# Full-height score matmuls for attention and retention through a zero-padded stationary buffer filled by GpSimd

A Trainium2 kernel in raw Bass, reviewed for correctness before it was run.

## The reference

~~~python
import jax, jax.numpy as jnp
from jax import lax
import numpy as np
D_MODEL = 1024
BATCH = 1
SEQ = 512
DEPTH = 2
GRID_W = 64
CTX_LEN = 256
HEAD_DIM = 64
GROUP_W = D_MODEL // 4
A_HEADS = GROUP_W // HEAD_DIM
A_KV = A_HEADS // 2
B_HEADS = GROUP_W // HEAD_DIM
B_KV = B_HEADS // 2
F_CH = 64
F_GROUPS = GROUP_W // F_CH
R_HEADS = GROUP_W // HEAD_DIM
MIX_W = 4 * GROUP_W
Q_BLOCK = 128
WINDOW = 128
RET_CHUNK = 128
ROPE_THETA = 10000.0
FF_DIM = -(-8 * D_MODEL // (3 * 256)) * 256
ALPHA = (2.0 * DEPTH) ** 0.25
BETA = (8.0 * DEPTH) ** -0.25
NORM_EPS = 1e-6
NEG_INF = -1e30
F32 = jnp.float32
SPLITS = (A_HEADS * HEAD_DIM, A_KV * HEAD_DIM, A_KV * HEAD_DIM,
          B_HEADS * HEAD_DIM, B_KV * HEAD_DIM, B_KV * HEAD_DIM,
          F_GROUPS * F_CH,
          GROUP_W, GROUP_W, GROUP_W, GROUP_W)
SPLIT_IDX = tuple(int(i) for i in np.cumsum(SPLITS)[:-1])
IN_W = sum(SPLITS)
kernel_name = 'hybrid_parallel_group_dit_block'
def layer_norm(x, w=None, b=None):
    xf = x.astype(F32)
    mu = jnp.mean(xf, -1, keepdims=True)
    var = jnp.mean(jnp.square(xf - mu), -1, keepdims=True)
    y = (xf - mu) * lax.rsqrt(var + NORM_EPS)
    if w is not None:
        y = y * w.astype(F32) + b.astype(F32)
    return y.astype(x.dtype)
def rms_norm(x, w):
    xf = x.astype(F32)
    y = xf * lax.rsqrt(jnp.mean(jnp.square(xf), -1, keepdims=True) + NORM_EPS) * w.astype(F32)
    return y.astype(x.dtype)
def modulate(x, shift, scale):
    return layer_norm(x) * (1.0 + scale) + shift
def post_norm(x, y, w, b):
    return layer_norm(ALPHA * x + y, w, b)
def heads(t):
    return t.reshape(t.shape[:-1] + (t.shape[-1] // HEAD_DIM, HEAD_DIM))
def group_q(q, n_kv):
    return q.reshape(q.shape[:2] + (n_kv, q.shape[2] // n_kv, q.shape[3]))
def rope_tables(pos, n_freq):
    inv = ROPE_THETA ** (-jnp.arange(n_freq, dtype=F32) / n_freq)
    ang = pos[:, None] * inv[None, :]
    return jnp.cos(ang), jnp.sin(ang)
def rotate(x, cos, sin):
    f = cos.shape[-1]
    c = cos[None, :, None, :].astype(x.dtype)
    s = sin[None, :, None, :].astype(x.dtype)
    x1, x2 = x[..., :f], x[..., f:]
    return jnp.concatenate([x1 * c - x2 * s, x2 * c + x1 * s], -1)
def rope_2d(x, tab):
    cos_r, sin_r, cos_c, sin_c = tab
    h = x.shape[-1] // 2
    return jnp.concatenate([rotate(x[..., :h], cos_r, sin_r), rotate(x[..., h:], cos_c, sin_c)], -1)
def gqa_attend(q, k, v, sink):
    s = jnp.einsum('bqkgd,bskd->bkgqs', q, k).astype(F32) * (q.shape[-1] ** -0.5)
    if sink is not None:
        snk = jnp.broadcast_to(sink.astype(F32)[None, :, :, None, None], s.shape[:-1] + (1,))
        p = jax.nn.softmax(jnp.concatenate([s, snk], -1), axis=-1)[..., :-1]
    else:
        p = jax.nn.softmax(s, axis=-1)
    o = jnp.einsum('bkgqs,bskd->bqkgd', p.astype(v.dtype), v)
    return o.reshape(o.shape[:2] + (-1,))
def global_attention(q, k, v):
    B, S, KV, G, d = q.shape
    nb = S // Q_BLOCK
    qb = jnp.moveaxis(q.reshape(B, nb, Q_BLOCK, KV, G, d), 1, 0)
    o = lax.map(lambda blk: gqa_attend(blk, k, v, None), qb)
    return jnp.moveaxis(o, 0, 1).reshape(B, S, -1)
def window_attention(q, k, v, k_c, v_c, sink):
    B, S, KV, G, d = q.shape
    nb = S // Q_BLOCK
    w3 = 3 * Q_BLOCK
    lc = k_c.shape[1]
    qb = q.reshape(B, nb, Q_BLOCK, KV, G, d)
    def band(t):
        tp = jnp.pad(t, ((0, 0), (Q_BLOCK, Q_BLOCK), (0, 0), (0, 0))).reshape(B, nb + 2, Q_BLOCK, KV, d)
        return jnp.concatenate([tp[:, :-2], tp[:, 1:-1], tp[:, 2:]], axis=2)
    kw, vw = band(k), band(v)
    scale = d ** -0.5
    s_loc = jnp.einsum('bnqkgd,bnskd->bnkgqs', qb, kw).astype(F32) * scale
    blk = jnp.arange(nb, dtype=jnp.int32)[:, None]
    qpos = blk * Q_BLOCK + jnp.arange(Q_BLOCK, dtype=jnp.int32)[None, :]
    kpos = (blk - 1) * Q_BLOCK + jnp.arange(w3, dtype=jnp.int32)[None, :]
    kp = kpos[:, None, :]
    valid = (jnp.abs(kp - qpos[:, :, None]) <= WINDOW) & (kp >= 0) & (kp < S)
    s_loc = jnp.where(valid[None, :, None, None], s_loc, NEG_INF)
    s_ctx = jnp.einsum('bnqkgd,bskd->bnkgqs', qb, k_c).astype(F32) * scale
    s_snk = jnp.broadcast_to(sink.astype(F32)[None, None, :, :, None, None], s_loc.shape[:-1] + (1,))
    p = jax.nn.softmax(jnp.concatenate([s_loc, s_ctx, s_snk], -1), axis=-1)
    p_loc = p[..., :w3].astype(v.dtype)
    p_ctx = p[..., w3:w3 + lc].astype(v.dtype)
    o = (jnp.einsum('bnkgqs,bnskd->bnqkgd', p_loc, vw)
         + jnp.einsum('bnkgqs,bskd->bnqkgd', p_ctx, v_c))
    return o.reshape(B, S, -1)
def fourier_mix(u, f_mix):
    B, L, _ = u.shape
    ug = u.astype(F32).reshape(B, L, F_GROUPS, F_CH)
    z = jnp.fft.fft2(ug, axes=(1, 3), norm='ortho').real.astype(u.dtype)
    return jnp.einsum('blgc,gce->blge', z, f_mix).reshape(B, L, -1)
def retention_scan(q, k, v, log_g, state0):
    Bn, L, H, _ = q.shape
    n = L // RET_CHUNK
    def chunks(t):
        return t.reshape(Bn, n, RET_CHUNK, H, t.shape[-1]).transpose(1, 0, 3, 2, 4)
    idx = jnp.arange(RET_CHUNK, dtype=F32)
    diff = idx[:, None] - idx[None, :]
    decay_in = jnp.where(diff >= 0, jnp.exp(log_g[:, None, None] * jnp.maximum(diff, 0.0)), 0.0)
    xi = jnp.exp(log_g[:, None] * (idx + 1.0))[None, :, :, None]
    zeta = jnp.exp(log_g[:, None] * (RET_CHUNK - 1.0 - idx))[None, :, :, None]
    g_chunk = jnp.exp(log_g * RET_CHUNK)[None, :, None, None]
    def step(state, blk):
        qi, ki, vi = blk
        inner = jnp.einsum('bhqd,bhsd->bhqs', qi, ki) * decay_in
        o = jnp.einsum('bhqs,bhsv->bhqv', inner, vi) + jnp.einsum('bhqd,bhdv->bhqv', qi, state) * xi
        state = state * g_chunk + jnp.einsum('bhsd,bhsv->bhdv', ki * zeta, vi)
        return state, o
    state, o = lax.scan(step, state0, (chunks(q), chunks(k), chunks(v)))
    return o.transpose(1, 0, 3, 2, 4).reshape(Bn, L, H, v.shape[-1]), state
def retention_state(k, v, log_g):
    L = k.shape[1]
    w = jnp.exp(log_g[:, None] * (L - 1.0 - jnp.arange(L, dtype=F32))[None, :])
    return jnp.einsum('blhd,blhv,hl->bhdv', k, v, w)
def bidir_retention(ql, kl, vl, qc, kc, vc, log_g, need_ctx):
    Bn, _, H, dk = ql.shape
    zeros = jnp.zeros((Bn, H, dk, vl.shape[-1]), F32)
    o_l = 0.0
    o_c = 0.0
    for direction in range(2):
        f = (lambda t: t[:, ::-1]) if direction == 1 else (lambda t: t)
        lg = log_g[direction]
        if need_ctx:
            oc, s_ctx = retention_scan(f(qc), f(kc), f(vc), lg, zeros)
            o_c = o_c + f(oc)
        else:
            s_ctx = retention_state(f(kc), f(vc), lg)
        ol, _ = retention_scan(f(ql), f(kl), f(vl), lg, s_ctx)
        o_l = o_l + f(ol)
    return o_l, (o_c if need_ctx else None)
def retention_out(o, g, gn_w):
    mu = jnp.mean(o, -1, keepdims=True)
    var = jnp.mean(jnp.square(o - mu), -1, keepdims=True)
    on = ((o - mu) * lax.rsqrt(var + NORM_EPS)).reshape(o.shape[:2] + (-1,)) * gn_w.astype(F32)
    return (jax.nn.silu(g.astype(F32)) * on).astype(g.dtype)
def swiglu(h, w_gu, w_dn):
    g, u = jnp.split(h @ w_gu, 2, axis=-1)
    return (jax.nn.silu(g) * u) @ w_dn
def mixer(hl, hc, w_in, a_qn, a_kn, b_sink, f_mix, r_decay, r_gn, w_out, grid_tab, seq_tab, need_ctx):
    pl = jnp.split(hl @ w_in, SPLIT_IDX, axis=-1)
    pc = jnp.split(hc @ w_in, SPLIT_IDX, axis=-1)
    qa = rope_2d(rms_norm(heads(pl[0]), a_qn), grid_tab)
    ka = rope_2d(rms_norm(heads(pl[1]), a_kn), grid_tab)
    ka_c = rms_norm(heads(pc[1]), a_kn)
    va, va_c = heads(pl[2]), heads(pc[2])
    a_l = global_attention(group_q(qa, A_KV), jnp.concatenate([ka, ka_c], 1), jnp.concatenate([va, va_c], 1))
    sink = b_sink.reshape(B_KV, B_HEADS // B_KV)
    qb = rope_2d(heads(pl[3]), grid_tab)
    kb = rope_2d(heads(pl[4]), grid_tab)
    kb_c, vb, vb_c = heads(pc[4]), heads(pl[5]), heads(pc[5])
    b_l = window_attention(group_q(qb, B_KV), kb, vb, kb_c, vb_c, sink)
    f_l = fourier_mix(pl[6], f_mix)
    log_g = jax.nn.log_sigmoid(r_decay.astype(F32))
    cos_t, sin_t = seq_tab
    kscale = HEAD_DIM ** -0.5
    qr = rotate(heads(pl[7]), cos_t, sin_t).astype(F32)
    kr = rotate(heads(pl[8]), cos_t, sin_t).astype(F32) * kscale
    o_l, o_c = bidir_retention(qr, kr, heads(pl[9]).astype(F32),
                               heads(pc[7]).astype(F32), heads(pc[8]).astype(F32) * kscale,
                               heads(pc[9]).astype(F32), log_g, need_ctx)
    r_l = retention_out(o_l, pl[10], r_gn)
    y_l = jnp.concatenate([a_l, b_l, f_l, r_l], -1) @ w_out
    if not need_ctx:
        return y_l, None
    a_c = gqa_attend(group_q(rms_norm(heads(pc[0]), a_qn), A_KV), ka_c, va_c, None)
    b_c = gqa_attend(group_q(heads(pc[3]), B_KV), kb_c, vb_c, sink)
    f_c = fourier_mix(pc[6], f_mix)
    r_c = retention_out(o_c, pc[10], r_gn)
    y_c = jnp.concatenate([a_c, b_c, f_c, r_c], -1) @ w_out
    return y_l, y_c
def setup_inputs(seed: int = 0) -> dict:
    key = jax.random.key(seed)
    ks = jax.random.split(key, 20)
    D = D_MODEL
    def nrm(k, shape, s):
        return jax.random.normal(k, shape, F32) * s
    gamma0 = 1.0 - 2.0 ** (-5.0 - jnp.arange(R_HEADS, dtype=F32))
    decay_logit = jnp.log(gamma0 / (1.0 - gamma0))
    return {
        'x': nrm(ks[0], (BATCH, SEQ, D), 1.0),
        'c': nrm(ks[1], (BATCH, D), 1.0),
        'ctx': nrm(ks[2], (BATCH, CTX_LEN, D), 1.0),
        'c_ctx': nrm(ks[3], (D,), 1.0),
        'w_mod': nrm(ks[4], (DEPTH, D, 6 * D), 0.5 * D ** -0.5),
        'b_mod': nrm(ks[5], (DEPTH, 6 * D), 0.02),
        'w_in': nrm(ks[6], (DEPTH, D, IN_W), D ** -0.5),
        'a_q_norm': 1.0 + nrm(ks[7], (DEPTH, HEAD_DIM), 0.02),
        'a_k_norm': 1.0 + nrm(ks[8], (DEPTH, HEAD_DIM), 0.02),
        'b_sink': nrm(ks[9], (DEPTH, B_HEADS), 0.5),
        'f_mix': nrm(ks[10], (DEPTH, F_GROUPS, F_CH, F_CH), F_CH ** -0.5),
        'r_decay': decay_logit[None, None, :] + nrm(ks[11], (DEPTH, 2, R_HEADS), 0.05),
        'r_gn_w': 1.0 + nrm(ks[12], (DEPTH, GROUP_W), 0.02),
        'w_out': nrm(ks[13], (DEPTH, MIX_W, D), BETA * MIX_W ** -0.5),
        'ln1_w': 1.0 + nrm(ks[14], (DEPTH, D), 0.02),
        'ln1_b': nrm(ks[15], (DEPTH, D), 0.02),
        'w_gate_up': nrm(ks[16], (DEPTH, D, 2 * FF_DIM), D ** -0.5),
        'w_down': nrm(ks[17], (DEPTH, FF_DIM, D), BETA * FF_DIM ** -0.5),
        'ln2_w': 1.0 + nrm(ks[18], (DEPTH, D), 0.02),
        'ln2_b': nrm(ks[19], (DEPTH, D), 0.02),
    }
def reference(x, c, ctx, c_ctx, w_mod, b_mod, w_in, a_q_norm, a_k_norm, b_sink, f_mix, r_decay,
              r_gn_w, w_out, ln1_w, ln1_b, w_gate_up, w_down, ln2_w, ln2_b):
    S = x.shape[1]
    rows = S // GRID_W
    t = jnp.arange(rows * GRID_W, dtype=jnp.int32)
    row = (t // GRID_W).astype(F32)
    col = (t % GRID_W).astype(F32)
    axis_freq = HEAD_DIM // 4
    grid_tab = rope_tables(row, axis_freq) + rope_tables(col, axis_freq)
    seq_tab = rope_tables(t.astype(F32), HEAD_DIM // 2)
    for layer in range(DEPTH):
        need_ctx = layer < DEPTH - 1
        mod_l = jax.nn.silu(c) @ w_mod[layer] + b_mod[layer]
        sh1, sc1, g1, sh2, sc2, g2 = [m[:, None, :] for m in jnp.split(mod_l, 6, axis=-1)]
        mod_c = jax.nn.silu(c_ctx) @ w_mod[layer] + b_mod[layer]
        csh1, csc1, cg1, csh2, csc2, cg2 = jnp.split(mod_c, 6, axis=-1)
        y_l, y_c = mixer(modulate(x, sh1, sc1), modulate(ctx, csh1, csc1), w_in[layer],
                         a_q_norm[layer], a_k_norm[layer], b_sink[layer], f_mix[layer], r_decay[layer],
                         r_gn_w[layer], w_out[layer], grid_tab, seq_tab, need_ctx)
        x = post_norm(x, g1 * y_l, ln1_w[layer], ln1_b[layer])
        x = post_norm(x, g2 * swiglu(modulate(x, sh2, sc2), w_gate_up[layer], w_down[layer]),
                      ln2_w[layer], ln2_b[layer])
        if need_ctx:
            ctx = post_norm(ctx, cg1 * y_c, ln1_w[layer], ln1_b[layer])
            ctx = post_norm(ctx, cg2 * swiglu(modulate(ctx, csh2, csc2), w_gate_up[layer], w_down[layer]),
                            ln2_w[layer], ln2_b[layer])
    return x
_drawn_inputs = setup_inputs
def setup_inputs(seed=0):
    import zlib
    import numpy as np
    out = dict(_drawn_inputs(seed))
    spreads = {}
    factors = {'ctx': 3.921,
     'c_ctx': 2.954,
     'b_mod': 5.306,
     'a_q_norm': 33.922,
     'a_k_norm': 29.09,
     'b_sink': 25.64,
     'r_gn_w': 51.831}
    for name, (base, spread) in spreads.items():
        noise = np.random.default_rng([zlib.crc32(name.encode()), seed]).standard_normal(out[name].shape)
        drawn = base * np.exp(spread * noise) if base else spread * noise
        out[name] = __import__('jax').numpy.asarray(drawn.astype(out[name].dtype))
    for name, factor in factors.items():
        out[name] = (out[name] * factor).astype(out[name].dtype)
    return out
~~~

## The kernel before

This version passed the check below.

Parts that the change does not touch are left out, as marked.

~~~python
from contextlib import ExitStack
import numpy as np
import concourse.bass as bass
from concourse import mybir
ALU = mybir.AluOpType
ACT = mybir.ActivationFunctionType
F32 = mybir.dt.float32
R32 = mybir.dt.float32r
AX = mybir.AxisListType.X
P = 128
D = 1024
DEPTH = 2
CTX, SEQ = 256, 512
TOK = CTX + SEQ
NT = TOK // P
CT = CTX // P
HD = 64
FF = 2816
FC = FF // P
HALF = FC // 2
KC = D // P
GRID_W = 64
ALPHA = (2.0 * DEPTH) ** 0.25
EPS = 1e-6
NEG = -1e30
RING = 8
LAT = list(range(CT, NT))
ALL = list(range(NT))
SEGMENTS = {"modA": [0] * 8, "win": [4] * 9, "modB": [0] * 8, "modG": [0] * 4, "wout": [4] * 4, "modC": [0] * 4,
            "gu0": [4] * HALF, "dn0": [4, 4, 3] * 2, "gu1": [4] * HALF, "dn1": [4, 4, 3] * 2}
MOD_BLOCKS = {"modA": [0, 1, 2, 3], "modB": [6, 7, 8, 9], "modG": [4, 5], "modC": [10, 11]}
# ... lines 32 to 82 left out
def build(nc, x, c, ctx_in, c_ctx, w_mod, b_mod, w_in, a_q_norm, a_k_norm, b_sink, f_mix, r_decay,
# ... lines 84 to 86 left out
    with stack:
# ... lines 88 to 95 left out
        X = place("resid", [P, NT, D])
# ... lines 97 to 101 left out
        PR = at[0]
        at[0] += 62720
        BR = at[0]
# ... lines 105 to 108 left out
        k_ret = place("k_ret", [P, 2, TOK], offset=PR + 30720)
        v_ret = place("v_ret", [P, NT, 256], offset=PR + 36864)
        gate_ret = place("gate_ret", [P, NT, 256], offset=PR + 43008)
        u_four = place("u_four", [P, 2, TOK], offset=PR + 49152)
        post = place("post", [P, 2, 512], offset=PR + 55296)
        rope_grid = place("rope_grid", [P, 4, 2, HD], offset=PR + 60160)
        pre = place("pre", [P, NT, 512], offset=BR)
        tmp1 = place("tmp1", [P, 512], offset=BR + 12288)
        tmp2 = place("tmp2", [P, 512], offset=BR + 14336)
# ... lines 118 to 125 left out
        dft_lat = place("dft_lat", [P, 4, 2, 512], offset=PR)
        o_ret = place("o_ret", [P, NT, 256], offset=PR + 16384)
        g_mat = place("g_mat", [P, 2, 256], offset=PR + 22528)
        dft_ctx = place("dft_ctx", [P, 2, 2, 256], offset=PR + 24576)
        chan = place("chan", [P, 2, P], offset=PR + 28672)
        mix_bd = place("mix_bd", [P, 2, P], offset=PR + 29696)
        y_ret = place("y_ret", [P, 2, 256], offset=PR + 30720)
        gn_w = place("gn_w", [P, 256], offset=PR + 32768)
        four_ab = place("four_ab", [P, NT, 512], offset=BR)
        hid = place("hid", [P, HALF, TOK], offset=PR)
        silu_g = place("silu_g", [P, 2, TOK], offset=PR + 33792)
        hs_hi = place("hs_hi", [P, 3, TOK], R32, offset=PR + 39936)
        hs_lo = place("hs_lo", [P, 3, TOK], R32, offset=PR + 49152)
        xn = place("xn", [P, 2, D], offset=PR + 39936)
        hbuf = place("hbuf", [P, 2, D], offset=PR + 48128)
        bc = place("bc", [P, 4, D], offset=BR)
        ident = place("ident", [P, P])
        rope_seq = place("rope_seq", [P, 4, 2, HD])
        mask = place("mask", [P, 2, P])
        mod_row = place("mod_row", [3, 2, 512])
        qk_w = place("qk_w", [P, 2, HD])
        st = place("st", [P, NT, 34])
        c_row = place("c_row", [2 * KC, P], offset=PR)
        c_silu = place("c_silu", [P, 2, KC])
        mod_col = place("mod_col", [P, 4, KC, 2])
        ssq = place("ssq", [P, NT, 6])
        rms = place("rms", [P, NT, 6])
        sink = place("sink", [P, 4])
        nsink = place("nsink", [P, 4])
        lg_raw = place("lg_raw", [P, 8])
        lg = place("lg", [P, 3, 4])
        rowmax = place("rowmax", [P, 4])
        negmax = place("negmax", [P, 4])
        expsum = place("expsum", [P, 4])
# ... lines 160 to 166 left out
        sel = place("sel", [3, 2])
        assert at[0] <= nc.sbuf_usable_end, at[0]
        ps = stack.enter_context(nc.psum_tensor("ps", [P, 8, 512], F32))
        sems = {}
        def sem(*name):
            key = "_".join(str(n) for n in name)
            if key not in sems:
                sems[key] = stack.enter_context(nc.semaphore(key))
# ... lines 175 to 181 left out
        N_CONST = 5
        def tiles_of(l):
            return ALL if l < DEPTH - 1 else LAT
        def block_tiles(l, b):
            return tiles_of(l) if b in (2, 4) else ALL
        def pre_count(l, b, n):
# ... lines 188 to 193 left out
        MOD_KEYS = [(*key, i) for key in ORDER for i in range(len(MOD_BLOCKS.get(key[1], ())))]
        MOD_OUT = {}
# ... lines 196 to 219 left out
        def hid_slot_wait(e, l, p, j):
# ... lines 221 to 224 left out
            elif p >= 2:
                e.wait_ge(ring_used, SLOT0[(l, "dn1")])
        def attn_items(l):
            items = []
            for g in "AB":
                for t in tiles_of(l):
# ... lines 231 to 234 left out
                    else:
                        keys = [0, 1] + [k for k in (t - 1, t, t + 1) if CT <= k < NT]
                    items += [(g, t, h, keys) for h in range(4)]
            return items
        def ret_items(l):
            items = []
            for h in range(4):
                items += [(h, s, True) for s in ALL]
                if l < DEPTH - 1:
                    items += [(h, s, False) for s in range(CT)]
            return items
        NORMS = [("pre", 0)] + [(l, w) for l in range(DEPTH) for w in (1, 2)]
        def signals(name, l):
            if isinstance(l, tuple):
                if l[0] == "pre":
                    return 0 if name in ("var1", "sd1", "scale1", "normed") else NT
                return len(tiles_of(l[0]))
            nt, blocks = len(tiles_of(l)), [len(block_tiles(l, b)) for b in range(5)]
            n_attn, n_ret, need_ctx = len(attn_items(l)), len(ret_items(l)), l < DEPTH - 1
            return {
                "win_acc": sum(blocks) - 5, "wout_acc": 2 * (nt - 1), "dn_acc": 4 * (nt - 1),
                "pre_ready": sum(blocks), "post_ready": sum(blocks[:4]), "qk_T": sum(blocks[:4]),
                "qk_read": sum(blocks[:4]), "ssq_ready": NT, "rms_sd": NT, "qkw_in": 32 if l == 0 else 48,
                "scores_ready": n_attn, "neg_ready": n_attn, "probs_ready": n_attn, "probs_T_done": n_attn,
                "probs_T_ready": n_attn, "probs_T2_ready": sum(len(i[3]) > 4 for i in attn_items(l)),
                "values_done": n_attn, "o_read": n_attn, "o_T": 2 * nt, "o_hi": 2 * nt, "o_T_lo": 2 * nt,
                "sink_in": 16, "lg_in": 16, "lg_exp": 1, "lg_ln": 1, "delta_in": 16,
                "ret_scores": n_ret, "decayed_ready": n_ret, "ret_values": n_ret, "o_ret_ready": 4,
                "strip_arg": 4, "strip_exp": 12, "strip_ready": 4,
                "four_in": 16 * (7 if need_ctx else 6), "gn_in": 16, "mix_zero": 1, "g_done": 1, "g_ready": 1,
                "ab_done": nt, "ab_ready": nt, "gvar": nt, "gsd": nt, "y_ret_ready": nt, "y_T": nt, "y_hi": nt,
                "y_lo": nt, "four_done": 4 if need_ctx else 2, "four_hi": 4 if need_ctx else 2,
                "four_lo": 4 if need_ctx else 2, "norm_in": 64, "silu_ready": 2 * HALF, "hid_ready": 2 * HALF,
                "hid_hi": 4 * HALF, "hid_split": 4 * HALF, "wout_read": 2 * nt, "dn_read": 4 * nt,
            }[name]
        def need(e, name, l, n):
            before = NORMS[:NORMS.index(l)] if isinstance(l, tuple) else range(l)
            e.wait_ge(sem(name), n + sum(signals(name, k) for k in before))
        block = stack.enter_context(nc.Block())
        @block.sync
        def _(sp):
            def send(u, src):
                if u >= 2:
                    unit_release_wait(sp, u - 2)
                sp.dma_start(stage[:, u % 2, 0:src[1]].rearrange(src[2], **src[3]), src[0]).then_inc(unit_in[u % 2], 16)
            def rows(w, k0, n, c0, width):
                return (w[k0 * P:(k0 + n) * P, c0:c0 + width].rearrange("(k p) c -> p k c", p=P), n * width,
                        "p (k c) -> p k c", {"k": n})
            def gu_src(l, h, f):
                return w_gate_up[l, :, h * FF:(h + 1) * FF].rearrange("(k p) c -> p k c", p=P)[:, :, bass.ds(f * P, P)]
            for l, seg in ORDER:
                u0 = UNIT0[(l, seg)]
                if seg in MOD_BLOCKS:
                    for i, b in enumerate(MOD_BLOCKS[seg]):
                        m = BLOCK0[(l, seg)] + i
                        if m >= 2:
                            sp.wait_ge(mod_out, sum(MOD_OUT[MOD_KEYS[m - 2]]))
                        sp.dma_start(mod_row[2:3, m % 2, :], b_mod[l:l + 1, b * 512:(b + 1) * 512]).then_inc(bias_row_in[m % 2], 16)
                        for h in range(2):
                            send(u0 + 2 * i + h, rows(w_mod[l], 4 * h, 4, b * 512, 512))
                elif seg == "win":
                    for b in range(4):
                        for h in range(2):
                            send(u0 + 2 * b + h, rows(w_in[l], 4 * h, 4, b * 512, 512))
                    send(u0 + 8, rows(w_in[l], 0, 8, 2048, 256))
                elif seg == "wout":
                    for i in range(4):
                        send(u0 + i, rows(w_out[l], 4 * (i % 2), 4, (i // 2) * 512, 512))
                elif seg[:2] == "gu":
                    f0 = HALF * int(seg[2])
                    dst = [stage[:, q, :].rearrange("p (k g c) -> p k g c", k=KC, g=2) for q in range(2)]
                    def send_gu(e, f):
                        for h in range(2):
# ... lines 308 to 314 left out
                            send_gu(e, i * 2 + (f0 + e))
                    unit_release_wait(sp, u0 + HALF - 3)
                    send_gu(HALF - 1, f0 + HALF - 1)
                else:
                    f0 = HALF * int(seg[2])
                    for i in range(6):
                        k0 = f0 + 4 * (i % 3)
                        send(u0 + i, rows(w_down[l], k0, SEGMENTS[seg][i], (i // 3) * 512, 512))
            for n, t in enumerate(LAT):
                sp.wait_ge(sem("x_ready"), n + 1)
                sp.dma_start(out[0, (t - CT) * P:(t - CT + 1) * P, :], X[:, t, :]).then_inc(sem("out_sent"), 16)
            sp.wait_ge(sem("out_sent"), 16 * len(LAT))
        @block.gpsimd
        def _(pool):
            def split(g, par, j, n_hi):
                nc.gpsimd.tensor_copy(ring_hi[:, g % RING, :], stage[:, par, j * 512:(j + 1) * 512]).then_inc(w_hi, 1)
                pool.wait_ge(w_hi, n_hi)
                nc.gpsimd.tensor_tensor(ring_lo[:, g % RING, :], stage[:, par, j * 512:(j + 1) * 512],
                                        ring_hi[:, g % RING, :].bitcast(F32), ALU.subtract).then_inc(w_ready, 1)
            for l, seg in ORDER:
                u0, g0 = UNIT0[(l, seg)], SLOT0[(l, seg)]
                if seg in MOD_BLOCKS:
                    continue
                for n in SEGMENTS[seg]:
                    unit_wait(pool, u0)
                    for j in range(n):
                        if g0 >= RING:
                            pool.wait_ge(ring_used, g0 - 7)
                        split(g0, u0 % 2, j, g0 + 1)
                        g0 += 1
                    u0 += 1
        @block.tensor
        def _(pe):
            def product(o, a_hi, a_lo, b_hi, b_lo, first, last):
                nc.tensor.matmul(o, a_hi, b_hi, start=first, stop=False)
                nc.tensor.matmul(o, a_hi, b_lo, start=False, stop=False)
                return nc.tensor.matmul(o, a_lo, b_hi, start=False, stop=last)
            def mod_segment(l, seg):
                for i, b in enumerate(MOD_BLOCKS[seg]):
                    m = BLOCK0[(l, seg)] + i
                    if m >= 2:
                        pe.wait_ge(mod_row_ready, m - 1)
                    for h in range(2):
                        u = UNIT0[(l, seg)] + 2 * i + h
                        unit_wait(pe, u)
                        for k in range(4):
                            mm = nc.tensor.matmul(ps[0:2, m % 2, :], c_silu[:, :, 4 * h + k],
                                                  stage[:, u % 2, k * 512:(k + 1) * 512],
                                                  start=(4 * h + k == 0), stop=(4 * h + k == 7))
                        mm.then_inc(mod_used, 1)
# ... lines 365 to 387 left out
            def project(l):
# ... lines 389 to 401 left out
                for b in range(5):
                    tiles = block_tiles(l, b)
                    width, ks, slots = (512, 1, 8) if b < 4 else (256, 2, 4)
                    for j in range(slots):
                        pe.wait_ge(w_ready, g + 1)
                        for n, t in enumerate(tiles):
                            if j == 0 and b == 0:
                                need(pe, "act_ready", key, n + 1)
                            elif j == 0:
                                pb = block_tiles(l, b - 1)
                                if t in pb:
                                    need(pe, "pre_ready", l, pre_count(l, b - 1, pb.index(t)))
                                else:
                                    pb = block_tiles(l, b - 2)
                                    need(pe, "pre_ready", l, pre_count(l, b - 2, pb.index(t)))
                            for q in range(ks):
                                k = ks * j + q
                                s = slice(t * P, (t + 1) * P)
                                w = slice(q * width, (q + 1) * width)
                                mm = product(ps[:, t, 0:width], act_hi[:, k, s], act_lo[:, k, s],
                                             ring_hi[:, g % RING, w], ring_lo[:, g % RING, w], k == 0, k == KC - 1)
                            if n == len(tiles) - 1:
                                mm.then_inc(ring_used, 1)
                            elif j == slots - 1:
                                mm.then_inc(sem("win_acc"), 1)
                        g += 1
                        if 0 < b < 4 and j >= 2:
                            pt = block_tiles(l, b - 1)
                            if j - 2 < len(pt):
                                tpose(b - 1, j - 2, pt[j - 2])
                for n, t in enumerate(block_tiles(l, 3)):
                    tpose(3, n, t)
            def attention(l):
                items = attn_items(l)
                tiles = tiles_of(l)
                total = len(items)
                def scores(i):
                    g, t, h, keys = items[i]
                    rows = slice((h // 2) * HD, (h // 2) * HD + HD)
                    q = qk_attn[g][rows, h % 2, t * P:(t + 1) * P]
                    kT = qk_attn[g]
                    bank = 2 * (i % 2)
                    if i >= 2:
                        need(pe, "probs_ready", l, i - 1)
                    runs, col = [], 0
                    for k in keys:
                        if runs and runs[-1][1] + runs[-1][2] == k and (col // 512 == runs[-1][0] // 512):
                            runs[-1][2] += 1
                        else:
                            runs.append([col, k, 1])
                        col += P
                    flat = ps[:, bank:bank + 2, :].rearrange("p b n -> p (b n)")
                    for r, (c0, k0, m) in enumerate(runs):
                        edge = g == "B" and t >= CT
                        masks = [(kk, 0 if kk < t else 1) for kk in range(k0, k0 + m) if edge and kk >= CT and kk != t]
                        mm = nc.tensor.matmul(flat[:, c0:c0 + m * P], q, kT[rows, 2, k0 * P:(k0 + m) * P],
                                              start=True, stop=not masks, skip_group_check=True)
                        for a, (kk, which) in enumerate(masks):
                            o = c0 + (kk - k0) * P
                            mm = nc.tensor.matmul(flat[:, o:o + P], ident[:, :], mask[:, which, :],
                                                  start=False, stop=(a == len(masks) - 1), skip_group_check=True)
                    mm.then_inc(sem("scores_ready"), 1)
                def transpose_probs(i):
                    _, _, _, keys = items[i]
                    need(pe, "probs_ready", l, i + 1)
                    if i >= 1:
                        need(pe, "probs_T_ready", l, i)
                        n = sum(len(items[a][3]) > 4 for a in range(i))
                        if n:
                            need(pe, "probs_T2_ready", l, n)
                    flat = ps[:, 4:6, :].rearrange("p b n -> p (b n)")
                    for k in range(len(keys)):
                        mm = nc.tensor.transpose(flat[:, k * P:(k + 1) * P], probs[:, i % 3, k * P:(k + 1) * P], ident[:, :])
                    mm.then_inc(sem("probs_T_done"), 1)
                def values(i):
                    g, t, h, keys = items[i]
                    need(pe, "probs_T_ready", l, i + 1)
                    n = sum(len(items[a][3]) > 4 for a in range(i + 1))
                    if n:
                        need(pe, "probs_T2_ready", l, n)
                    if i >= 2:
                        need(pe, "o_read", l, i - 1)
                    for a, k in enumerate(keys):
                        mm = nc.tensor.matmul(ps[:, 6 + i % 2, 0:HD], probs_T[:, i % 2, a * P:(a + 1) * P],
                                              v_attn[g][:, k, (h // 2) * HD:(h // 2 + 1) * HD],
                                              start=(a == 0), stop=(a == len(keys) - 1))
                    mm.then_inc(sem("values_done"), 1)
                def out_T(q):
                    need(pe, "o_read", l, 4 * q + 4)
                    for k in range(2):
                        mm = nc.tensor.transpose(ps[:, 7, 256 + k * P:256 + (k + 1) * P], o_attn[:, q % 2, k * P:(k + 1) * P], ident[:, :])
                    mm.then_inc(sem("o_T"), 1)
                for s in range(total + 5):
# ... lines 495 to 497 left out
                        transpose_probs(s - 2)
                    if 3 <= s < total + 3:
                        i = s - 3
                        if i % 2 and i >= 5:
                            need(pe, "o_T_lo", l, (i - 1) // 4)
                        values(i)
                    if s >= 4 and (s - 4) % 4 == 3 and s - 4 < total:
                        out_T((s - 4) // 4)
            def retention(l):
                items = ret_items(l)
                per = len(items) // 4
                need_ctx = l < DEPTH - 1
                n_t = len(tiles_of(l))
                def scores(i):
                    h, s, lat = items[i]
                    rows = slice((h % 2) * HD, (h % 2) * HD + HD)
                    cols = slice(CTX, TOK) if lat else slice(0, CTX)
                    if i >= 2:
                        need(pe, "decayed_ready", l, i - 1)
                    elif i == 0:
                        need(pe, "probs_ready", l, len(attn_items(l)))
                    mm = nc.tensor.matmul(ps[:, i % 2, 0:cols.stop - cols.start], k_ret[rows, h // 2, s * P:(s + 1) * P],
                                          q_ret[rows, h // 2, cols], start=True, stop=True)
                    mm.then_inc(sem("ret_scores"), 1)
                def values(i):
                    h, s, lat = items[i]
                    need(pe, "decayed_ready", l, i + 1)
                    first = i % per == 0
                    if first and h >= 2:
                        need(pe, "o_ret_ready", l, h - 1)
                    queries = range(4) if lat else range(2)
                    for a in queries:
                        col = (a if lat else 4 + a) * HD
                        mm = nc.tensor.matmul(ps[:, 2 + h % 2, col:col + HD], decayed[:, i % 2, a * P:(a + 1) * P],
                                              v_ret[:, s, h * HD:(h + 1) * HD], start=(first and a == 0),
                                              stop=(i % per == per - 1 and a == queries[-1]), skip_group_check=True)
                    mm.then_inc(sem("ret_values"), 1)
                for s in range(len(items) + 2):
# ... lines 536 to 539 left out
            def fourier(l):
# ... lines 541 to 544 left out
                for ch in range(2):
                    for w in range(2):
                        mm = nc.tensor.matmul(ps[:, 4, ch * 256 + w * P:ch * 256 + (w + 1) * P], chan[:, w, :], mix_bd[:, ch, :],
                                              start=True, stop=True)
                mm.then_inc(sem("g_done"), 1)
                need(pe, "g_ready", l, 1)
                for n, t in enumerate(tiles):
                    if n >= 2:
                        need(pe, "ab_ready", l, n - 1)
# ... lines 554 to 689 left out
            pe.wait_ge(sem("c_row_ready"), 1)
            nc.tensor.transpose(ps[:, 0, 0:2 * KC], c_row[:, :], ident[0:2 * KC, 0:2 * KC]).then_inc(sem("c_T"), 1)
            pe.wait_ge(c_ready, 1)
            mod_segment(0, "modA")
            for n in range(NT):
                transposes(("pre", 0), n)
            for l in range(DEPTH):
# ... lines 697 to 699 left out
                mod_segment(l, "modB")
                pe.wait_ge(mod_out_read, mod_done(l, "modB"))
                need(pe, "qk_read", l, sum(len(block_tiles(l, b)) for b in range(4)))
                attention(l)
# ... lines 704 to 721 left out
        def _(act):
            a = nc.scalar
            def mod_segment(l, seg):
                for i, b in enumerate(MOD_BLOCKS[seg]):
                    m = BLOCK0[(l, seg)] + i
                    n, k = MOD_OUT[(l, seg, i)]
                    if m >= 2:
                        act.wait_ge(mod_out, sum(MOD_OUT[MOD_KEYS[m - 2]]))
                    act.wait_ge(mod_used, 2 * (m + 1))
                    a.activation(mod_row[0:2, m % 2, :], ps[0:2, m % 2, :], ACT.Copy).then_inc(mod_row_ready, 1)
# ... lines 732 to 769 left out
            def project(l):
                tp = [0]
                def read_T(b, n, t):
# ... lines 773 to 780 left out
                    else:
                        ins = a.activation(k_ret[:, :, s], src[:, 0:2, :], ACT.Copy)
                    ins.then_inc(sem("qk_read"), 1)
                    tp[0] += 1
                for b in range(5):
                    if 0 < b < 4:
                        if b == 1:
                            for n, t in enumerate(ALL):
                                need(act, "ssq_ready", l, n + 1)
                                a.activation(rms[:, t, :], ssq[:, t, :], ACT.Sqrt, bias=eps[:, :], scale=1.0 / HD).then_inc(sem("rms_sd"), 1)
                        for n, t in enumerate(block_tiles(l, b - 1)):
                            read_T(b - 1, n, t)
# ... lines 793 to 850 left out
            def retention(l):
# ... lines 852 to 854 left out
                need(act, "lg_in", l, 16)
                a.activation(lg_raw[:, :], lg_raw[:, :], ACT.Exp, scale=-1.0).then_inc(sem("lg_exp"), 1)
                need(act, "lg_exp", l, 1)
                a.activation(lg_raw[:, :], lg_raw[:, :], ACT.Ln, bias=1.0).then_inc(sem("lg_ln"), 1)
                def strips(h):
                    if h >= 2:
# ... lines 861 to 868 left out
                def head_out(h):
                    need(act, "ret_values", l, per * (h + 1))
                    src = ps[:, 2 + h % 2, :].rearrange("p (t v) -> p t v", v=HD)
                    if need_ctx:
                        a.activation(o_ret[:, 0:CT, h * HD:(h + 1) * HD], src[:, 4:6, :], ACT.Copy, scale=0.125)
                    a.activation(o_ret[:, CT:NT, h * HD:(h + 1) * HD], src[:, 0:4, :], ACT.Copy, scale=0.125).then_inc(sem("o_ret_ready"), 1)
                strips(0)
                strips(1)
# ... lines 877 to 880 left out
            def fourier(l):
# ... lines 882 to 884 left out
                if need_ctx:
                    act.dma_start(dft_ctx[:, :, :, :], tab["dft_ctx"]).then_inc(sem("four_in"), 16)
                act.dma_start(chan[:, :, :], tab["chan"]).then_inc(sem("four_in"), 16)
                need(act, "mix_zero", l, 1)
                for g in range(4):
# ... lines 890 to 936 left out
            def down_hi(l, fh):
                cols = slice(0 if l < DEPTH - 1 else CTX, TOK)
                need(act, "hid_ready", l, (fh + 1) * HALF)
                for p in (2 * fh, 2 * fh + 1):
                    for j in range(HALF):
                        hid_slot_wait(act, l, p, j)
                        a.activation(hid_slot(p, j)[0][:, cols], hid[:, j, cols], ACT.Copy).then_inc(sem("hid_hi"), 1)
            act.dma_start(c_row[0:KC, :], c[0].rearrange("(k p) -> k p", p=P)).then_inc(c_in, 16)
            act.dma_start(c_row[KC:2 * KC, :], c_ctx.rearrange("(k p) -> k p", p=P)).then_inc(c_in, 16)
            act.dma_start(sel[:, :], tab["sel"]).then_inc(const_in, 16)
            act.dma_start(ident[:, :], tab["ident"]).then_inc(const_in, 16)
            act.dma_start(rope_seq[:, :, :, :], tab["rope_seq"]).then_inc(const_in, 16)
            act.dma_start(mask[:, :, :], tab["mask"]).then_inc(const_in, 16)
            act.dma_start(rope_grid[:, :, :, :], tab["rope_grid"]).then_inc(const_in, 16)
            act.dma_start(X[:, CT:NT, :], x[0].rearrange("(t p) d -> p t d", p=P)).then_inc(x_in, 16)
            act.dma_start(X[:, 0:CT, :], ctx_in[0].rearrange("(t p) d -> p t d", p=P)).then_inc(x_in, 16)
            act.wait_ge(c_in, 32)
            a.activation(c_row[:, :], c_row[:, :], ACT.Silu).then_inc(sem("c_row_ready"), 1)
            act.wait_ge(sem("c_T"), 1)
            a.activation(c_silu[:, :, :], ps[:, 0, 0:2 * KC].rearrange("p (s k) -> p s k", s=2), ACT.Copy).then_inc(c_ready, 1)
            mod_segment(0, "modA")
            act.wait_ge(x_in, 32)
            act.wait_ge(sem("eps_ready"), 1)
            norm_steps(("pre", 0), ALL, False)
            for l in range(DEPTH):
                tiles = tiles_of(l)
                nt = len(tiles)
                act.dma_start(qk_w[:, 0, :], a_q_norm[l].partition_broadcast(P)).then_inc(sem("qkw_in"), 16)
                act.dma_start(qk_w[:, 1, :], a_k_norm[l].partition_broadcast(P)).then_inc(sem("qkw_in"), 16)
                if l > 0:
                    act.dma_start(rope_grid[:, :, :, :], tab["rope_grid"]).then_inc(sem("qkw_in"), 16)
                act.dma_start(sink[:, :], b_sink[l].partition_broadcast(P)).then_inc(sem("sink_in"), 16)
                act.dma_start(lg_raw[:, :], r_decay[l].rearrange("a b -> (a b)").partition_broadcast(P)).then_inc(sem("lg_in"), 16)
                project(l)
                mod_segment(l, "modB")
                need(act, "sink_in", l, 16)
                need(act, "post_ready", l, pre_count(l, 3, NT - 1))
                attention(l)
                need(act, "values_done", l, len(attn_items(l)))
                need(act, "o_T", l, 2 * nt)
                act.dma_start(delta[:, :], tab["delta"]).then_inc(sem("delta_in"), 16)
                act.dma_start(dft_lat[:, :, :, :], tab["dft_lat"]).then_inc(sem("four_in"), 16)
                retention(l)
                fourier(l)
                need(act, "four_done", l, 4 if l < DEPTH - 1 else 2)
                load_norm(l, ln1_w, ln1_b)
                mod_segment(l, "modG")
                norm_steps((l, 1), tiles, True)
                load_norm(l, ln2_w, ln2_b)
                gate_half(l, 0)
# ... lines 987 to 991 left out
                down_hi(l, 1)
                norm_steps((l, 2), tiles, True)
        @block.vector
        def _(dve):
# ... lines 996 to 1077 left out
            def project(l):
# ... lines 1079 to 1102 left out
                def arrange(b, n, t):
# ... lines 1104 to 1108 left out
                    if b == 0:
                        need(dve, "rms_sd", l, n + 1)
                        link(v.reciprocal(ssq[:, t, :], rms[:, t, :]))
                        link(v.tensor_tensor(tmp1[:, 0:384].rearrange("p (h d) -> p h d", d=HD),
                                             src[:, 0:384].rearrange("p (h d) -> p h d", d=HD),
                                             ssq[:, t, :].unsqueeze(2).to_broadcast([P, 6, HD]), ALU.mult))
                        dst, q_to = (tmp1, by_head) if lat else (o, by_key_head)
                        v.tensor_tensor(q_to(dst), by_head(tmp1),
                                        qk_w[:, 0:1, :].unsqueeze(1).to_broadcast([P, 2, 2, HD]), ALU.mult)
                        ins = v.tensor_tensor(dst[:, 256:384].rearrange("p (h d) -> p h d", d=HD),
                                              tmp1[:, 256:384].rearrange("p (h d) -> p h d", d=HD),
                                              qk_w[:, 1:2, :].to_broadcast([P, 2, HD]), ALU.mult)
                        if lat:
                            link(ins)
                            ins = rotate(o[:, 0:384], tmp1[:, 0:384], 6, True, t)
                    elif b == 1:
                        if lat:
                            ins = rotate(o[:, 0:384], src[:, 0:384], 6, True, t)
                        else:
                            v.tensor_copy(by_key_head(o), by_head(src))
                            ins = v.tensor_copy(o[:, 256:384], src[:, 256:384])
                    elif b == 2:
                        if lat:
                            v.tensor_copy(o[:, 0:256], src[:, 0:256])
                            ins = rotate(o[:, 256:512], src[:, 256:512], 4, False, t)
                        else:
                            ins = v.tensor_copy(o, src)
                    else:
                        ins = rotate(o[:, 0:256], src[:, 0:256], 4, False, t) if lat else v.tensor_copy(o[:, 0:256], src[:, 0:256])
                    done(ins, "post_ready")
                    tp[0] += 1
                need(dve, "qkw_in", l, 32 if l == 0 else 48)
                for b in range(4):
                    tiles = block_tiles(l, b)
                    if b == 0:
                        for n, t in enumerate(tiles):
                            need(dve, "pre_ready", l, n + 1)
                            link(v.tensor_tensor(tmp2[:, 0:384], pre[:, t, 0:384], pre[:, t, 0:384], ALU.mult))
                            done(v.reduce_sum(ssq[:, t, :], tmp2[:, 0:384].rearrange("p (h d) -> p h d", d=HD), AX), "ssq_ready")
                    for n, t in enumerate(tiles):
                        need(dve, "pre_ready", l, pre_count(l, b, n))
                        arrange(b, n, t)
            def attention(l):
                items = attn_items(l)
                total = len(items)
                def maxima(i):
                    g, t, h, keys = items[i]
                    need(dve, "scores_ready", l, i + 1)
                    flat = ps[:, 2 * (i % 2):2 * (i % 2) + 2, :].rearrange("p b n -> p (b n)")
                    m = slice(i % 4, i % 4 + 1)
                    link(v.reduce_max(rowmax[:, m], flat[:, 0:len(keys) * P], AX))
                    if g == "A":
                        ins = v.tensor_scalar_mul(negmax[:, m], rowmax[:, m], -0.125)
                    else:
                        ins = v.tensor_scalar(negmax[:, m], rowmax[:, m], -0.125, nsink[:, h:h + 1], ALU.mult, ALU.min)
                    done(ins, "neg_ready")
                def read_T(i):
# ... lines 1166 to 1171 left out
                def output(i):
                    g, t, h, keys = items[i]
                    m = slice(i % 4, i % 4 + 1)
                    q = i // 4
                    if g == "B":
# ... lines 1177 to 1341 left out
_INS = ["x", "c", "ctx", "c_ctx", "w_mod", "b_mod", "w_in", "a_q_norm", "a_k_norm", "b_sink", "f_mix", "r_decay",
        "r_gn_w", "w_out", "ln1_w", "ln1_b", "w_gate_up", "w_down", "ln2_w", "ln2_b"]
_OUTS = [((1, SEQ, D), "float32")]
def kernel(**inputs):
# ... lines 1346 to 1351 left out
    for name in _INS:
        a = _np.ascontiguousarray(inputs[name])
        arrays[f"in_{name}_dram"] = a
        args.append(nc.dram_tensor(f"in_{name}_dram", a.shape, _mybir.dt.from_np(a.dtype), kind="ExternalInput").ap())
    for i, (shape, dtype) in enumerate(_OUTS):
        dt = _mybir.dt.from_np(_np.dtype(dtype))
        args.append(nc.dram_tensor(f"out_{i}_dram", shape, dt, kind="ExternalOutput").ap())
# ... lines 1359 to 1363 left out
~~~

## The change

The score matmuls of both attention groups and of retention used to contract over 64 partitions, starting at partition 0 or 64 depending on the head. They now contract over all 128 partitions: GpSimd copies each head's 64 stationary rows into a four-slot buffer `padded` whose other rows are zero, so the other head's rows of the moving operand contribute nothing. To cost no SBUF, `padded` lies over `rope_seq`, which is idle after projection and is loaded again for the second layer. The weight split's `hi` copy on GpSimd also becomes a `tensor_scalar` with multiply by 1.0 and add 0.0.

~~~diff
--- before.py
+++ after.py
@@ -140,8 +140,9 @@
         hbuf = place("hbuf", [P, 2, D], offset=PR + 48128)
         bc = place("bc", [P, 4, D], offset=BR)
         ident = place("ident", [P, P])
         rope_seq = place("rope_seq", [P, 4, 2, HD])
+        padded = place("padded", [P, 4, P], offset=at[0] - 2048)
         mask = place("mask", [P, 2, P])
         mod_row = place("mod_row", [3, 2, 512])
         qk_w = place("qk_w", [P, 2, HD])
         st = place("st", [P, NT, 34])
@@ -253,13 +254,13 @@
             n_attn, n_ret, need_ctx = len(attn_items(l)), len(ret_items(l)), l < DEPTH - 1
             return {
                 "win_acc": sum(blocks) - 5, "wout_acc": 2 * (nt - 1), "dn_acc": 4 * (nt - 1),
                 "pre_ready": sum(blocks), "post_ready": sum(blocks[:4]), "qk_T": sum(blocks[:4]),
-                "qk_read": sum(blocks[:4]), "ssq_ready": NT, "rms_sd": NT, "qkw_in": 32 if l == 0 else 48,
+                "qk_read": sum(blocks[:4]), "ssq_ready": NT, "rms_sd": NT, "qkw_in": 32 if l == 0 else 64,
                 "scores_ready": n_attn, "neg_ready": n_attn, "probs_ready": n_attn, "probs_T_done": n_attn,
                 "probs_T_ready": n_attn, "probs_T2_ready": sum(len(i[3]) > 4 for i in attn_items(l)),
                 "values_done": n_attn, "o_read": n_attn, "o_T": 2 * nt, "o_hi": 2 * nt, "o_T_lo": 2 * nt,
-                "sink_in": 16, "lg_in": 16, "lg_exp": 1, "lg_ln": 1, "delta_in": 16,
+                "sink_in": 16, "lg_in": 16, "lg_exp": 1, "pad_zero": 1, "q_pad": n_attn, "k_pad": n_ret, "lg_ln": 1, "delta_in": 16,
                 "ret_scores": n_ret, "decayed_ready": n_ret, "ret_values": n_ret, "o_ret_ready": 4,
                 "strip_arg": 4, "strip_exp": 12, "strip_ready": 4,
                 "four_in": 16 * (7 if need_ctx else 6), "gn_in": 16, "mix_zero": 1, "g_done": 1, "g_ready": 1,
                 "ab_done": nt, "ab_ready": nt, "gvar": nt, "gsd": nt, "y_ret_ready": nt, "y_T": nt, "y_hi": nt,
@@ -326,14 +327,38 @@
             sp.wait_ge(sem("out_sent"), 16 * len(LAT))
         @block.gpsimd
         def _(pool):
             def split(g, par, j, n_hi):
-                nc.gpsimd.tensor_copy(ring_hi[:, g % RING, :], stage[:, par, j * 512:(j + 1) * 512]).then_inc(w_hi, 1)
+                nc.gpsimd.tensor_scalar(ring_hi[:, g % RING, :], stage[:, par, j * 512:(j + 1) * 512], 1.0, 0.0,
+                                        ALU.mult, ALU.add).then_inc(w_hi, 1)
                 pool.wait_ge(w_hi, n_hi)
                 nc.gpsimd.tensor_tensor(ring_lo[:, g % RING, :], stage[:, par, j * 512:(j + 1) * 512],
                                         ring_hi[:, g % RING, :].bitcast(F32), ALU.subtract).then_inc(w_ready, 1)
+            def pads(l):
+                items, rets = attn_items(l), ret_items(l)
+                need(pool, "qk_read", l, sum(len(block_tiles(l, b)) for b in range(4)))
+                for a in range(2):
+                    other = slice((1 - a) * HD, (1 - a) * HD + HD)
+                    z = nc.gpsimd.memset(padded[other, 2 * a:2 * a + 2, :], 0.0)
+                z.then_inc(sem("pad_zero"), 1)
+                need(pool, "pad_zero", l, 1)
+                for i, (g, t, h, _) in enumerate(items):
+                    rows = slice((h // 2) * HD, (h // 2) * HD + HD)
+                    if i >= 4:
+                        need(pool, "scores_ready", l, i - 3)
+                    nc.gpsimd.tensor_scalar(padded[rows, h, :], qk_attn[g][rows, h % 2, t * P:(t + 1) * P], 1.0, 0.0,
+                                            ALU.mult, ALU.add).then_inc(sem("q_pad"), 1)
+                need(pool, "scores_ready", l, len(items))
+                for i, (h, s, _) in enumerate(rets):
+                    rows = slice((h % 2) * HD, (h % 2) * HD + HD)
+                    if i >= 2:
+                        need(pool, "ret_scores", l, i - 1)
+                    nc.gpsimd.tensor_scalar(padded[rows, 2 * (h % 2) + i % 2, :], k_ret[rows, h // 2, s * P:(s + 1) * P],
+                                            1.0, 0.0, ALU.mult, ALU.add).then_inc(sem("k_pad"), 1)
             for l, seg in ORDER:
                 u0, g0 = UNIT0[(l, seg)], SLOT0[(l, seg)]
+                if seg == "modB":
+                    pads(l)
                 if seg in MOD_BLOCKS:
                     continue
                 for n in SEGMENTS[seg]:
                     unit_wait(pool, u0)
@@ -436,11 +461,11 @@
                 tiles = tiles_of(l)
                 total = len(items)
                 def scores(i):
                     g, t, h, keys = items[i]
-                    rows = slice((h // 2) * HD, (h // 2) * HD + HD)
-                    q = qk_attn[g][rows, h % 2, t * P:(t + 1) * P]
+                    q = padded[:, h, :]
                     kT = qk_attn[g]
+                    need(pe, "q_pad", l, i + 1)
                     bank = 2 * (i % 2)
                     if i >= 2:
                         need(pe, "probs_ready", l, i - 1)
                     runs, col = [], 0
@@ -453,9 +478,9 @@
                     flat = ps[:, bank:bank + 2, :].rearrange("p b n -> p (b n)")
                     for r, (c0, k0, m) in enumerate(runs):
                         edge = g == "B" and t >= CT
                         masks = [(kk, 0 if kk < t else 1) for kk in range(k0, k0 + m) if edge and kk >= CT and kk != t]
-                        mm = nc.tensor.matmul(flat[:, c0:c0 + m * P], q, kT[rows, 2, k0 * P:(k0 + m) * P],
+                        mm = nc.tensor.matmul(flat[:, c0:c0 + m * P], q, kT[:, 2, k0 * P:(k0 + m) * P],
                                               start=True, stop=not masks, skip_group_check=True)
                         for a, (kk, which) in enumerate(masks):
                             o = c0 + (kk - k0) * P
                             mm = nc.tensor.matmul(flat[:, o:o + P], ident[:, :], mask[:, which, :],
@@ -509,16 +534,16 @@
                 need_ctx = l < DEPTH - 1
                 n_t = len(tiles_of(l))
                 def scores(i):
                     h, s, lat = items[i]
-                    rows = slice((h % 2) * HD, (h % 2) * HD + HD)
                     cols = slice(CTX, TOK) if lat else slice(0, CTX)
+                    need(pe, "k_pad", l, i + 1)
                     if i >= 2:
                         need(pe, "decayed_ready", l, i - 1)
                     elif i == 0:
                         need(pe, "probs_ready", l, len(attn_items(l)))
-                    mm = nc.tensor.matmul(ps[:, i % 2, 0:cols.stop - cols.start], k_ret[rows, h // 2, s * P:(s + 1) * P],
-                                          q_ret[rows, h // 2, cols], start=True, stop=True)
+                    mm = nc.tensor.matmul(ps[:, i % 2, 0:cols.stop - cols.start], padded[:, 2 * (h % 2) + i % 2, :],
+                                          q_ret[:, h // 2, cols], start=True, stop=True)
                     mm.then_inc(sem("ret_scores"), 1)
                 def values(i):
                     h, s, lat = items[i]
                     need(pe, "decayed_ready", l, i + 1)
@@ -964,8 +989,9 @@
                 act.dma_start(qk_w[:, 0, :], a_q_norm[l].partition_broadcast(P)).then_inc(sem("qkw_in"), 16)
                 act.dma_start(qk_w[:, 1, :], a_k_norm[l].partition_broadcast(P)).then_inc(sem("qkw_in"), 16)
                 if l > 0:
                     act.dma_start(rope_grid[:, :, :, :], tab["rope_grid"]).then_inc(sem("qkw_in"), 16)
+                    act.dma_start(rope_seq[:, :, :, :], tab["rope_seq"]).then_inc(sem("qkw_in"), 16)
                 act.dma_start(sink[:, :], b_sink[l].partition_broadcast(P)).then_inc(sem("sink_in"), 16)
                 act.dma_start(lg_raw[:, :], r_decay[l].rearrange("a b -> (a b)").partition_broadcast(P)).then_inc(sem("lg_in"), 16)
                 project(l)
                 mod_segment(l, "modB")
@@ -1136,9 +1162,9 @@
                     else:
                         ins = rotate(o[:, 0:256], src[:, 0:256], 4, False, t) if lat else v.tensor_copy(o[:, 0:256], src[:, 0:256])
                     done(ins, "post_ready")
                     tp[0] += 1
-                need(dve, "qkw_in", l, 32 if l == 0 else 48)
+                need(dve, "qkw_in", l, 32 if l == 0 else 64)
                 for b in range(4):
                     tiles = block_tiles(l, b)
                     if b == 0:
                         for n, t in enumerate(tiles):
~~~

## The check

The check is the build for the chip, then a run in the instruction-level simulator with its race detector on. The run must end, and the outputs must be finite and agree with the reference within bounds. The ways it can end:

A. it passes
B. a data race: two accesses to the same memory (SBUF, PSUM or DRAM) that nothing orders, a PSUM bank conflict among them
C. a semaphore race: a wait that different increments can meet, or an increment or clear that is not ordered with a wait and can change what the wait sees
D. deadlock or hang: instructions wait on each other for ever, whether the build finds the cycle, the simulator stops, or the run times out
E. NaN or inf turns up in an output or on the way
F. wrong values: finite, but they differ from the reference by more than the check allows
G. a read of memory that was never written or still holds another tile's data, or an access out of bounds
H. the build refuses the kernel: no space, an operand or instruction that the hardware rules do not allow, or a check of the builder such as low-precision accumulation
I. the chip stops the program with an error

## The review, before the run

**Aliasing of `padded` and `rope_seq`.** This is the riskiest part. `rope_seq` is 4·2·64·4 = 2048 bytes per partition, and `padded` is 4·128·4 = 2048 bytes at `at[0] - 2048`, so the overlay is exact if `place` advances by the plain size.
- Layer 0: the last reader of `rope_seq` is `rotate` on VectorE. The chain is `post_ready`, then the PE transpose, then `qk_read`. GpSimd waits for the full `qk_read` count before its memsets.
- Layer 1 reload: ScalarE issues the DMA after its layer-0 `head_out(3)` waited for all `ret_values`. Each retention score on PE precedes the last `ret_values` and itself waited for `k_pad`. Reads and writes of `padded` are therefore finished.
- VectorE waits for `qkw_in`: 64 in layer 1 plus 32 before it makes 96. The DMAs give 2·16 and then 4·16. The `signals` entry and the wait agree.

**Zero rows.** Slots 0 and 1 hold heads with rows 0:64 and get zeros in 64:128; slots 2 and 3 are the mirror. Attention uses slot `h` with rows from `h // 2`. Retention uses `2 * (h % 2) + i % 2` with rows from `h % 2`. Both agree with the memsets. Later copies touch only `rows`, so the zeros survive from attention into retention. The memsets are repeated in layer 1 after the reload. Only the second memset increments `pad_zero`; the first relies on GpSimd finishing its instructions in order. Per core that holds, and the kernel already uses the same form on VectorE.

**Slot reuse in attention.** Items come four per tile, so `h == i % 4`. The copy for item i waits for `scores_ready` ≥ i−3, so items 0..i−4 are done, which includes the last user of the slot. The increment sits on the last matmul of the item, mask matmuls included. PE waits for `q_pad` ≥ i+1.

**Slot reuse in retention.** All attention scores are awaited first. Copy i then waits for `ret_scores` ≥ i−1, so item i−2 is done. Item i−1 has the other parity and uses another slot, also across a head change.

**Counts over layers.** `n_attn` is 48 then 32, and `n_ret` is 32 then 24. `q_pad`, `k_pad` and `pad_zero` are all in `signals`, so the layer-1 offsets are right. Each has GpSimd as its only incrementer.

**Deadlock.** `pads(l)` runs when GpSimd reaches `modB`, after it has split all of `win`. Projection therefore cannot wait for work behind `pads`. `modB` matmuls read `stage` directly. The `wout` splits now come after `pads(l)` on GpSimd, but PE needs them only after retention. No cycle appears.

**New readers of old buffers.** GpSimd reads `qk_attn` and `k_ret` after all `qk_read`. The `dft_lat` DMA over `qk_attn` waits for all `values_done`, which implies every `q_pad`. `y_ret` and `gn_w` lie over `k_ret`; signals after the retention scores imply every `k_pad`. Part of that waiting is in lines not shown.

**Uninitialised or non-finite operands.** `kT[:, 2, ...]` holds both kv heads for every tile, since blocks 0 and 1 project `ALL` in both layers. `q_ret[:, h // 2, cols]` uses only latent columns in layer 1, which block 2 covers. Zero times finite data is zero.

**Numerics and legality.** x·1.0 + 0.0 is exact in fp32. The `hi` output keeps the float32r dtype and `lo` is still computed from the stored `hi`. The neighbouring `tensor_tensor` already writes float32r on GpSimd. No GpSimd operand is in PSUM, which the Trainium skill's PSUM page forbids. Partition starts are 0 and 64, with input and output on the same rows.

**Least trusted place:** the `rope_seq` overlay, with its reload and its dependence on `place`. The float32r `tensor_scalar` comes second.

Chances: A 83%, B 5%, C 1%, D 2%, E 1%, F 3%, G 1%, H 3%, I 1%.

Forecast: A.

## The result

The version passed the check.

## Which parts matter

Each of these was run through the same check:

- the change without its part at lines 330 to 336 (from `nc.gpsimd.tensor_copy(ring_hi[:, g % RING, :], stage[:, par, j * 512:(`) of the kernel before: deadlocked ("DeadlockException: Deadlock detected! / simulate(): machine quiescent with 21 timeline(s) still parked — deadlock: /   core 0 I-10658: parked on DeviceAcquire { device: Engine { engine: Activation, component: WAIT_STAGE }, role: OTHER, parts: DeviceParts { mask: 65535, mode: 0 } }")
- the change without its part at lines 513 to 520 (from `rows = slice((h % 2) * HD, (h % 2) * HD + HD)`) of the kernel before: failed with a data race ("RaceCondition: Single-core race (core 0) / WRITE(padded_95) without proper synchronization with prior op WRITE(padded_95) which is Pool instruction #128, but this WRITE is only synchronized with Pool instructions through #127. / Prior Instruction I-820 :  PL TensorScalarPtr wait:S[scores_ready]>=48 out=[dt.float32@padded_95_set:[[512, 64], [1, 128]]] in=[dt.float32@k_ret_60_set:[[1536, 64], [1, 128]], 1, 0] op0=AluOpType.mult reverse0=False op1=AluOpType.add reverse1=False apply_transpose=False is_tensor_scalar_addr=False is_scalar_tensor_tensor=False is")
- the change without its part at lines 968 to 1140 (from `act.dma_start(sink[:, :], b_sink[l].partition_broadcast(P)).then_inc(s`) of the kernel before: read memory that it had not written, or went out of bounds ("RuntimeError: Attempt to read data for sbuf tensor rope_seq_94 (id: 51) accessed memory that's potentially conflicting with /   - padded_95 (line 95, ")

## Why

**The left-out runs.** Each of three parts of the change is needed for the pass, and each run without one of them fails in a different way.

**Filling before use.** The first wait of PE's `scores(i)` in attention is `need(pe, "q_pad", l, i + 1)`. The only increments of `q_pad` are in `pads(l)` on GpSimd. With the GpSimd part left out the run deadlocked. In code order, PE passes `project` and `modB`, then its first attention score waits for `q_pad` to reach 1, and no instruction is left to raise it. VectorE's `maxima` waits for those scores, and ScalarE is held at the latest by its wait for `values_done`. The message names a parked Activation instruction but no semaphore, so the PE end is read from the code.

`pads(l)` stands at `modB`. Put before the `win` splits, GpSimd would wait for `qk_read` while projection waits for `w_ready` from GpSimd (not run).

**Reuse of a slot in retention.** Copy i goes to slot `2 * (h % 2) + i % 2`, which within a head was last used by item i−2. It waits with `need(pool, "ret_scores", l, i - 1)`. PE's score i−2 raised that count only after `need(pe, "k_pad", l, i + 1)`, which for that item needs i−1 copies complete. One chain therefore closes two hazards: PE's read before the new write, and GpSimd's old write before its new write.

With the PE retention part left out, the detector reported exactly the second hazard, a write of `padded` against a prior write of `padded`. The prior instruction waits for `scores_ready` ≥ 48 and reads `k_ret`. Six tiles, four heads and two groups make 48 attention items in layer 0, so it is that layer's first retention copy, i = 0. The next copy to its slot is i = 2. That copy's wait for `ret_scores` ≥ 1 no longer says anything about `k_pad`.

**Reuse of a slot in attention.** Copy i waits for `scores_ready` ≥ i−3, so items 0 to i−4 are done, and item i−4 was the last on slot `h`. The matching `q_pad` wait closes write after write here too. A wait of i−4 would leave that item open (not run).

**The overlay.** `padded` lies on `rope_seq`. In layer 0 GpSimd waits for the full `qk_read` before its memsets, and that count follows every `rotate`. In layer 1 ScalarE loads `rope_seq` again, after `head_out(3)` has waited for all `ret_values`, which follow every read and fill of `padded`. VectorE waits for 64 + 32 = 96 on `qkw_in`; the loads give 32 + 64.

With the reload and the VectorE wait left out, the wait and the loads agree at 80, so that wait can be met. The simulator instead refused the read of `rope_seq_94` because it conflicts with `padded_95`.

**Zeros.** Each memset clears the rows no copy writes: slots 0 and 1 at 64:128, slots 2 and 3 at 0:64. Attention picks the half by `h // 2` and retention by `h % 2`, and both match the slot's half. Full-height `kT` and `q_ret` then add 0 times finite data. A copy placed in a slot of the other half would mix two heads (not run).

**Not settled.** The first left-out part joins `pads` with the change from `tensor_copy` to `tensor_scalar`, so no run tests the latter alone. No run removes the memsets or the `pad_zero` wait alone; the first takes them out with all of `pads`. The body of `place` and `ORDER` are not printed.

## On a chip

Only the second of the two memsets raises `pad_zero`, and they write different partition halves. The Trainium skill's GPSIMD Engine Reference says consecutive Pool instructions are no barrier between Q7 cores, though an instruction completes only when all eight cores have signalled; that this covers the first memset on silicon is an inference from that page, not something the simulator run shows.

## The review in hindsight

The forecast was right. The deciding steps were the slot arithmetic and the overlay: "Reads and writes of `padded` are therefore finished", with 96 counted on both sides of `qkw_in`. The run without the reload confirms that this overlay had to be repaired in layer 1.

One step was right but left a link unstated. For retention the review wrote "Copy i then waits for `ret_scores` ≥ i−1, so item i−2 is done." That closes PE's read, but the paragraph does not name the `k_pad` wait that orders GpSimd's own two writes. The second run failed on exactly that pair. The review's remark on GpSimd "finishing its instructions in order" should not be stretched to such pairs: the detector did not accept program order for them.

## What to carry to other kernels

When one engine refills a rotating buffer that another reads, check write after write as well as read before write: the reader's wait on the fill count may be what orders the filler against itself. In the run without it, the race detector did not accept program order on GpSimd as enough. When a scratch buffer is laid over a constant table, find every later layer that reads the table, and check that the reload comes after the last scratch access and is counted in the reader's wait.
